# A change to a kernel

A Trainium2 kernel in Tile. Each change is traced through the code before it is run; then its result is given, and at the end why.

## The inputs

From the reference program:

~~~python
D_MODEL = 1024
BATCH = 1
SEQ = 256
DEPTH = 2
GRID_W = 64
CTX_LEN = 256
D_FF = ((8 * D_MODEL // 3 + 255) // 256) * 256
HALF_STEP = 0.5
N_MOD = 9
RMS_EPS = 1e-6
NEG_INF = -1e30
CONV_CH = D_MODEL // 4
CONV_K = 3
POOL_CH = D_MODEL // 4
POOL_WINDOWS = (2, 4, 8, 16)
POOL_GROUP = POOL_CH // 4
NA_HEAD_DIM = 64
NA_CH = D_MODEL // 2
NA_HEADS = NA_CH // NA_HEAD_DIM
NA_KH_MAX = 8
NA_KW = 16
NA_QC = 16
NA_KB = NA_QC + NA_KW - 1
D_MIX = CONV_CH + POOL_CH + NA_CH
OFF_B = CONV_CH
OFF_C = 2 * CONV_CH
OFF_P = 3 * CONV_CH
OFF_Q = 3 * CONV_CH + POOL_CH
OFF_K = OFF_Q + NA_CH
OFF_V = OFF_K + NA_CH
D_IN = OFF_V + NA_CH
HEAD_DIM = 64
SWA_Q_HEADS = 8
SWA_KV_HEADS = 2
SWA_WINDOW = 128
SB_HEADS = 8
SB_Q_BLOCK = 128
MOBA_HEADS = 8
MOBA_BLOCK = 256
MOBA_TOPK = 3
MOBA_Q_CHUNK = 16
BRANCH_WIDTH = 512
N_BRANCHES = 3
D_FF_2 = 2816
CONV_WIDTH = 3
ROPE_THETA = 10000.0
D_IN_2 = sum(IN_SIZES)
_drawn_inputs = setup_inputs
def setup_inputs(seed=0):
    out = dict(first_inputs(seed))
    for name, value in second_inputs(seed + 1).items():
        if name != "x":
            out[name + "_2"] = value
    return out
def setup_inputs(seed=0):
    import zlib
    import numpy as np
    out = dict(_drawn_inputs(seed))
    spreads = {}
    factors = {'b_mod': 2.696,
     'norm_g': 3.592,
     'rpb': 8.0,
     'norm_mix_2': 3.762,
     'sinks_2': 7.261,
     'norm_ffn_2': 2.798,
     'conv_b_2': 5.707,
     'norm_final_2': 2.822}
    for name, (base, spread) in spreads.items():
        noise = np.random.default_rng([zlib.crc32(name.encode()), seed]).standard_normal(out[name].shape)
        drawn = base * np.exp(spread * noise) if base else spread * noise
        out[name] = __import__('jax').numpy.asarray(drawn.astype(out[name].dtype))
    for name, factor in factors.items():
        out[name] = (out[name] * factor).astype(out[name].dtype)
    return out
~~~

## The kernel

This version passes the check below. Parts that the changes do not touch are left out, as marked.

~~~python
import numpy as np
import concourse.bacc as bacc
import concourse.bass as bass
import concourse.tile as tile
from concourse import mybir
from concourse.bass_utils import run_bass_kernel_spmd
F32 = mybir.dt.float32
BF16 = mybir.dt.bfloat16
F32R = mybir.dt.float32r
AF = mybir.ActivationFunctionType
ALU = mybir.AluOpType
AX = mybir.AxisListType
S = 256
KT = 8
FT = 22
HFT = 11
EPS = 1e-6
BIG = 1e30
HUGE = 3.0e38
FILL = (2, 3, 4, 5, 6, 7, 8, 9, 10, 12, 14, 16, 19, 20, 21, 22, 23, 24, 25, 26, 27, 28, 29, 31)
FINE = {("ffn_w_in", 0), ("ffn_w_in", 1), ("w_in", 4), ("w_in", 5), ("w_up", 0), ("w_up", 1), ("w_up", 2), ("w_in_2", 0), ("w_in_2", 1)}
WINDOWS = (2, 4, 8, 16)
PARAMS = (
    ("b_mod", 144), ("norm_g", 48), ("conv_w", 12), ("pool_scale", 4), ("final_g", 8),
    ("norm_mix", 16), ("b_gate", 48), ("sinks", 16), ("norm_ffn", 16), ("conv_w2", 264),
    ("conv_b2", 88), ("norm_final", 8),
)
NPAR = sum(n for _, n in PARAMS)
class Slots:
    def __init__(self):
        self.pools, self.idle, self.held = [], [], {}
    def add(self, pool, n):
        self.idle += range(len(self.pools), len(self.pools) + n)
        self.pools += [pool] * n
    def get(self, shape, dt, name):
        i = self.idle.pop(0)
        a = self.pools[i].tile(shape, dt, tag=f"a{i}", bufs=1, name=name)
        self.held[id(a)] = (i, a)
        return a
    def free(self, *tiles):
        for a in tiles:
            self.idle.append(self.held.pop(id(a))[0])
class Kernel:
    def __init__(self, tc, t, out):
        self.tc, self.nc, self.t, self.out = tc, tc.nc, t, out
        self.steps, self.ticks = [], 0
        self.chain, self.chained, self.table, self.last = False, None, None, None
        self.order, self.ready, self.begun, self.used = self.chunks(), [], 0, 0
    def tmp(self, n=512):
        return self.tp.tile([128, n], F32, tag="t", name="t")
    def act(self, dt=F32, name="act", n=512):
        return self.slots.get([128, n], dt, name)
    def bank(self, tag):
        return self.pp[tag].tile([128, 512], F32, tag="pt" if tag == "o" else tag, name=tag)
    @staticmethod
    def chunks():
        def ffn(l, s, n):
            a = [[("ffn_w_in", l, s, hf * HFT + j) for j in range(HFT)] for hf in range(2)]
            if n == 512:
                return sum(([*a[hf], *(("ffn_w_out", l, s, hf, m) for m in range(KT))] for hf in range(2)), [])
            return a[0] + a[1] + [("ffn_w_out", l, s, hf, m) for m in range(KT) for hf in range(2)]
        def mix(l):
            return [("w_in", l, c) for c in (4, 5, 6, 7, 8, 9, 3, 2, 0, 1)] + [("w_out", l, c) for c in range(4)]
        out = ffn(0, 0, 512) + mix(0) + ffn(0, 1, 512) + ffn(1, 0, 512) + mix(1) + ffn(1, 1, 256)
        for L in range(2):
            out += [("w_in_2", L, c) for c in range(27)] + [("w_branch", L, b, h) for b in range(3) for h in range(2)]
            out += [("w_out_2", L, c) for c in range(4)] + [("w_up", L, j) for j in range(FT)]
            out += [("w_down", L, hf, m) for m in range(KT) for hf in range(2)]
        return out
    def load(self, ap, n, between=None):
        nc = self.nc
        raw = self.wp.tile([128, 2048], F32, tag="raw", name="raw")
        if between is None:
            self.loaded = nc.sync.dma_start(raw[:, :n], ap)
        else:
            nc.sync.dma_start(raw[:, :n // 2], ap[:, :n // 2])
            between()
            nc.sync.dma_start(raw[:, n // 2:n], ap[:, n // 2:])
        return raw
    def split(self, hi, lo, src):
        self.nc.scalar.activation(hi, src, AF.Copy)
        self.nc.vector.tensor_sub(lo, src, hi.bitcast(F32))
    def weights(self, *key):
        assert self.order[self.used] == key, (key, self.order[self.used])
        while len(self.ready) < 2 and self.begun < len(self.order):
            self.ready.append(self.begin(*self.order[self.begun]))
            self.begun += 1
        self.used += 1
        return self.ready.pop(0)
    def begin(self, name, *at, halves=None):
        ap = self.t[name][at]
        n = ap.shape[-1]
        pieces = 4 if (name, at[-1]) in FINE else 2
        raw = self.load(ap, n, halves)
        hi = self.wp2.tile([128, 2048], F32R, tag="whi", name="whi")
        lo = self.wp2.tile([128, 2048], F32R, tag="wlo", name="wlo")
        step = n // 128 // pieces * 128
        for p in range(pieces):
            c = slice(p * step, (p + 1) * step if p < pieces - 1 else n)
            self.split(hi[:, c], lo[:, c], raw[:, c])
        return hi, lo
    def mm(self, *a, **k):
        i = self.nc.tensor.matmul(*a, **k)
        if self.chain:
            if self.chained is not None:
                self.after(i, self.chained)
            self.chained = i
    def mm3(self, ps, a, b, first, last):
        mm = self.mm
        mm(ps, a[0], b[0], start=first, stop=False)
        mm(ps, a[0], b[1], start=False, stop=False)
        mm(ps, a[1], b[0], start=False, stop=last)
    def w_at(self, w, kt, width, lo, n=128):
        c = kt * width + lo
        return w[0][:, c:c + n], w[1][:, c:c + n]
    def project(self, w, width, cols, ops, n):
        banks = [self.bank("mm") for _ in cols]
        k = len(ops)
        for i in range(k):
            for ps, c in zip(banks, cols):
                self.mm3(ps[:, :n], self.w_at(w, i, width, c), ops[i], i == 0, i == k - 1)
            if i in (k // 2 - 1, k - 1):
                self.tick()
        return banks
    def project_tok(self, w, width, c0, ops, tts):
        banks = [self.bank("mm") for _ in tts]
        k = len(ops)
        for ps, tt in zip(banks, tts):
            for i in range(k):
                a = tuple(o[:, tt * 128:tt * 128 + 128] for o in ops[i])
                self.mm3(ps[:, :256], a, self.w_at(w, i, width, c0, 256), i == 0, i == k - 1)
        return banks
    def squares(self, X, n):
        nc = self.nc
        acc = self.tmp()
        for kt in range(KT):
            sq = self.tmp() if kt else acc
            nc.scalar.activation(sq[:, :n], X[kt][:, :n], AF.Square)
            if kt:
                nc.vector.tensor_add(acc[:, :n], acc[:, :n], sq[:, :n])
        return acc
    def sums(self, ps, acc, n):
        for i in range(n // 128):
            self.nc.tensor.matmul(ps[:, i:i + 1], acc[:, i * 128:i * 128 + 128], self.ones[:, 0:1], start=True, stop=True)
    def rsqrt(self, ps, nt):
        nc = self.nc
        r = self.sp.tile([128, 4], F32, tag="r", name="r")
        nc.vector.tensor_scalar(r[:, :nt], ps[:, :nt], 1.0 / 1024.0, EPS, op0=ALU.mult, op1=ALU.add)
        self.power = nc.gpsimd.tensor_tensor(r[:, :nt], r[:, :nt], self.mhalf[:, :nt], op=ALU.pow)
        return r
    def spread(self, r, nt):
        nc = self.nc
        ps = self.bank("sc")
        for i in range(nt):
            nc.tensor.transpose(ps[:, i * 128:i * 128 + 128], r[:, i:i + 1].to_broadcast([128, 128]), self.ident)
        rb = self.rbp.tile([128, self.rbn], F32, tag="rb", name="rb")
        nc.vector.tensor_copy(rb[:, :nt * 128], ps[:, :nt * 128])
        return rb
    def stats(self, X, n, at=(0, 0)):
        acc = self.squares(X, n)
        def ms():
            ps = self.bank("pt")
            self.sums(ps, acc, n)
            self.r = self.rsqrt(ps, n // 128)
        def over():
            self.rb = self.spread(self.r, n // 128)
        self.later(at, ms, over)
    def later(self, at, *steps):
        self.steps, self.ticks = list(zip(at, steps)), -1
        self.tick()
    def tick(self):
        self.ticks += 1
        while self.steps and self.steps[0][0] <= self.ticks:
            self.steps.pop(0)[1]()
    def modnorm(self, l, i, n, nd):
        nc = self.nc
        pre = []
        segs = range(n // 256)
        for kt in range(KT):
            hi, lo = self.act(F32R, "xhi", 516), self.act(F32R, "xlo", 516)
            for r in range(nd // 256):
                c = slice(r * 258, r * 258 + 256)
                x = self.X[kt][:, r * 256:r * 256 + 256]
                sc = self.mod(l, i + 1, kt, r)
                nc.scalar.activation(hi[:, c], x, AF.Copy, scale=sc)
                nc.vector.scalar_tensor_tensor(out=lo[:, c], in0=x, scalar=sc, in1=hi[:, c].bitcast(F32), op0=ALU.mult, op1=ALU.subtract)
                self.split(hi[:, r * 258 + 256:r * 258 + 258], lo[:, r * 258 + 256:r * 258 + 258], self.M[l][i][kt // 2][:, :, kt % 2])
# ... lines 188 to 190 left out
        def normed():
            for kt in range(KT):
                t = self.act(name="n")
                nc.vector.tensor_tensor(t[:, :n], self.X[kt][:, :n], self.rb[:, :n], op=ALU.mult)
                for r in segs:
                    c = slice(r * 256, r * 256 + 256)
                    if r and kt % 2:
                        nc.vector.tensor_scalar(t[:, c], t[:, c], self.mod(l, i + 1, kt, r), self.mod(l, i, kt, r), op0=ALU.mult, op1=ALU.add)
                    else:
                        nc.scalar.activation(t[:, c], t[:, c], AF.Identity, bias=self.mod(l, i, kt, r), scale=self.mod(l, i + 1, kt, r))
                hi, lo = self.act(F32R, "hhi"), self.act(F32R, "hlo")
                self.split(hi[:, :n], lo[:, :n], t[:, :n])
                self.slots.free(t)
                ops.append((hi, lo))
        return pre, ops, normed
    def first_gates(self, finish):
        nc = self.nc
        pre, W, G, T, ops = [], [], [], [], []
        cols = (0, 128)
        def scaled(hf):
            for kt in range(4 * hf, 4 * hf + 4):
                hi, lo = self.act(F32R, "xhi"), self.act(F32R, "xlo")
                for r in range(2):
                    c = slice(r * 256, r * 256 + 256)
                    x, sc = self.X[kt][:, c], self.mod(0, 1, kt, r)
                    nc.scalar.activation(hi[:, c], x, AF.Copy, scale=sc)
                    nc.vector.scalar_tensor_tensor(out=lo[:, c], in0=x, scalar=sc, in1=hi[:, c].bitcast(F32), op0=ALU.mult, op1=ALU.subtract)
                pre.append((hi, lo))
        def products(w, banks, kts):
            for i in kts:
                for k, ps in enumerate(banks):
                    self.mm3(ps, self.w_at(w, i, 256, cols[k]), pre[i], i == 0, i == KT - 1)
        def normalized(banks):
            Y = []
            for ps in banks:
                y = self.act(name="y")
                nc.vector.tensor_mul(y, ps, rb)
                Y.append(y)
            G.append(Y)
        def load(hf):
            x = self.t["x"][hf]
            if hf:
                nc.sync.dma_start(self.X4[hf], x)
                W.append(self.begin(*self.order[hf]))
            else:
                nc.sync.dma_start(self.X4[0][:, 0:2], x[:, 0:2])
                W.append(self.begin(*self.order[0], halves=lambda: nc.sync.dma_start(self.X4[0][:, 2:4], x[:, 2:4])))
        def square(hf):
            sq = [self.act(name="sq") for _ in range(4 if hf else 2)]
            for i, kt in enumerate(range(4 * hf, 4 * hf + 4)):
                x, d = self.X[kt], sq[min(i, len(sq) - 1)]
                if hf == 0:
                    nc.gpsimd.tensor_tensor(d, x, x, op=ALU.mult)
                else:
                    nc.scalar.activation(d, x, AF.Square)
                if i:
                    eng = nc.vector if hf else nc.gpsimd
                    eng.tensor_tensor(sq[0], sq[0], d, op=ALU.add)
            return sq
        self.chain = True
        first, second = ([self.bank("mm") for _ in range(2)] for _ in range(2))
        self.mod_first(1, 0)
        load(0)
        scaled(0)
        s0 = square(0)
        products(W[0], first, (0, 1))
        self.mod_first(1, 1)
        products(W[0], first, (2, 3))
        load(1)
        s1 = square(1)
        scaled(1)
        products(W[0], first, (4, 5))
        self.mod_first(0, 0)
        products(W[0], first, (6,))
        ps = self.bank("pt")
        for i in range(4):
            for a in (s0, s1):
                self.mm(ps[:, i:i + 1], a[0][:, i * 128:i * 128 + 128], self.ones[:, 0:1], start=a is s0, stop=a is s1)
        self.slots.free(*s0, *s1)
        r = self.rsqrt(ps, 4)
        products(W[0], first, (7,))
        products(W[1], second, (0, 1))
        rb = self.spread(r, 4)
        normalized(first)
        self.mod_first(0, 1)
        products(W[1], second, (2, 3, 4))
        sh = self.act(name="sh")
        sv = sh[:, :256].rearrange("p (k c) -> p k c", c=32)
        nc.gpsimd.memset(sh[:, :256], 0.0)
        for q in range(4):
            nc.vector.tensor_copy(sv[:, 2 * q:2 * q + 2, 0:2], self.M[0][0][q].rearrange("p r k -> p k r"))
        o = self.bank("o")
        for j in range(2):
            for b in range(2):
                for kt in range(KT):
                    p = kt % 4
                    self.mm(o[32 * p:32 * p + 32, j * 256:j * 256 + 256], sv[:, kt, :], W[j][b][:, kt * 256:kt * 256 + 256].bitcast(F32),
                            start=b == 0 and kt < 4, stop=b == 1 and kt >= 4, tile_position=(0, 32 * p))
        oc = self.act(name="oc")
        nc.vector.tensor_copy(oc, o)
        products(W[1], second, (5, 6, 7))
        self.chain = False
        self.ready.append(self.begin(*self.order[2]))
        self.begun, self.used = 3, 2
        normalized(second)
        ps = self.bank("pt")
        for k in range(4):
            nc.tensor.transpose(ps[:, k * 128:k * 128 + 128], oc[:, k * 128:k * 128 + 128], self.ident)
        self.slots.free(oc)
        bias = self.sp.tile([128, 4, 2], F32, tag="pb", name="pb")
        nc.vector.tensor_reduce(bias, ps.rearrange("p (k a c) -> p k c a", k=4, a=4)[:, :, 0:2, :], axis=AX.X, op=ALU.add)
        bias = bias.rearrange("p k c -> p (k c)")
        for x in pre:
            self.slots.free(*x)
        self.slots.free(sh)
        for j, (g, y) in enumerate(G):
            for r in range(2):
# ... lines 308 to 311 left out
            finish(g)
            self.slots.free(g, y)
        for kt in range(KT):
            t = self.act(name="n")
            nc.vector.tensor_mul(t, self.X[kt], rb)
# ... lines 317 to 320 left out
            self.split(hi, lo, t)
            self.slots.free(t)
            ops.append((hi, lo))
        return ops
    def project_pre(self, w, cols, pre, ns):
        banks = [[self.bank("mm") for _ in range(ns)] for _ in cols]
        for r in range(ns):
            for bs, c in zip(banks, cols):
                for i in range(KT):
                    e = slice(r * 258, r * 258 + 258)
                    self.mm3(bs[r][:, :258], self.w_at(w, i, 256, c), (pre[i][0][:, e], pre[i][1][:, e]), i == 0, i == KT - 1)
                self.tick()
        return banks
    def residual(self, m, ps, l, i, n):
        for r in range(n // 256):
            c = slice(r * 256, r * 256 + 256)
            self.nc.vector.scalar_tensor_tensor(
                out=self.X[m][:, c], in0=ps[:, c], scalar=self.mod(l, i, m, r), in1=self.X[m][:, c],
                op0=ALU.mult, op1=ALU.add)
    def mod_tile(self, l, i, q):
        h = self.Mt.setdefault((l, i, q // 2), None)
        if h is None:
            h = self.Mt[l, i, q // 2] = self.cp.tile([128, 2, 2, 2], F32, name=f"m{l}_{i}_{q // 2}")
        return h[:, q % 2]
    def mod_chunk(self, l, i, q):
        nc = self.nc
        raw = self.load(self.t["w_mod"][l * 9 + i - 2, q], 2048)
        m = self.mod_tile(l, i, q)
        for kk in range(2):
            c = l * 72 + i * 8 + 2 * q + kk
            for r in range(2):
                w = raw[:, kk * 1024:kk * 1024 + 1024]
                nc.vector.tensor_tensor_reduce(out=w if r else self.junk, in0=w, in1=self.cb[:, r, :], scale=1.0,
                                               scalar=self.par["b_mod"][:, c:c + 1], op0=ALU.mult, op1=ALU.add, accum_out=m[:, r, kk:kk + 1])
        self.mod_done(l, i, q, m)
    def mod_done(self, l, i, q, m):
        nc = self.nc
        if i % 3 == 1:
            c = (l * 3 + i // 3) * 8 + 2 * q
            for r in range(2):
                nc.vector.scalar_tensor_tensor(out=m[:, r, :], in0=m[:, r, :], scalar=1.0, in1=self.par["norm_g"][:, c:c + 2], op0=ALU.add, op1=ALU.mult)
        elif i in (2, 8):
            nc.vector.tensor_scalar_mul(m, m, 0.5)
        self.M[l][i][q] = m
    def mod_first(self, i, hf):
        nc = self.nc
        ps = self.bank("sc")
        for kh in range(2):
            raw = self.load(self.t["w_mod0"][i, hf, kh], 2048)
            for kk in range(4):
                kt = 4 * kh + kk
                for p in range(4):
                    self.mm(ps[32 * p:32 * p + 32, :128], self.cs[:, kt, :], raw[:, kk * 512 + p * 128:kk * 512 + p * 128 + 128],
                                     start=(kt == 0), stop=(kt == KT - 1), tile_position=(0, 32 * p))
        a, b = self.tmp(128), self.tmp(128)
        nc.scalar.activation(a[:, :128], ps[:, :128], AF.Copy)
        nc.vector.transpose(b[:, :128], a[:, :128])
        b = b[:, :128].rearrange("p (k r) -> p r k", r=32)
        for qq in range(2):
            q = 2 * hf + qq
            m = self.mod_tile(0, i, q)
            c = i * 8 + 2 * q
            for r in range(2):
                nc.vector.tensor_add(m[:, r, :], b[:, r, 2 * qq:2 * qq + 2], self.par["b_mod"][:, c:c + 2])
            self.mod_done(0, i, q, m)
    def mod(self, l, i, kt, r):
        return self.M[l][i][kt // 2][:, r, kt % 2:kt % 2 + 1]
    def ffn1(self, l, s, i, n, fill):
        nc, t = self.nc, self.t
        fill = list(fill)
        first = l == s == 0
        npre = 512 // n
        at = [0]
        held = []
        def step():
            if fill and (n == 256 or at[0] in FILL):
                self.mod_chunk(*fill.pop(0))
            at[0] += 1
        def early():
            return [self.project_pre(self.weights("ffn_w_in", l, s, j), (0, 128), pre, n // 256) for j in range(npre)]
        def gate(j):
            g = self.tmp()
            if j < npre and not first:
                y = self.tmp()
                pa, pb = banks[j]
                for r in range(n // 256):
                    c = slice(r * 256, r * 256 + 256)
                    bias = self.sp.tile([128, 2], F32, tag="pb", name="pb")
# ... lines 409 to 414 left out
            else:
                if j == npre and not first:
                    normed()
                w = self.weights("ffn_w_in", l, s, j)
# ... lines 419 to 421 left out
            finish(g)
            if j == npre - 1 and not first:
                for x in pre:
                    self.slots.free(*x)
            if j == FT - 1:
                for x in ops:
                    self.slots.free(*x)
            step()
        def finish(g):
            if n == 512:
                hi, lo = self.act(F32R, "ghi"), self.act(F32R, "glo")
                held.extend((hi, lo))
            else:
                hl = self.act(F32R, "ghl")
                hi, lo = hl[:, :256], hl[:, 256:]
                held.append(hl)
            self.split(hi[:, :n], lo[:, :n], g[:, :n])
            G.append((hi[:, :n], lo[:, :n]))
        def down(m, hfs, G):
            ps = self.bank("mm")
            k = 0
            for hf in hfs:
                w = self.weights("ffn_w_out", l, s, hf, m)
                for jj in range(HFT):
                    self.mm3(ps[:, :n], self.w_at(w, jj, 128, 0), G[k], k == 0, k == len(G) - 1)
                    k += 1
                step()
            self.residual(m, ps, l, i + 2, n)
        G = []
        if first:
            ops = self.first_gates(finish)
            self.tables()
            at[0] = 2
        else:
            pre, ops, normed = self.modnorm(l, i, n, n)
            banks = early()
        for hfs in ([[0], [1]] if n == 512 else [[0, 1]]):
            for hf in hfs:
                for jj in range(HFT):
                    if hf or jj > 1 or not first:
                        gate(hf * HFT + jj)
            for m in range(KT):
                down(m, hfs, G)
            self.slots.free(*held)
            held.clear()
            G.clear()
        assert not fill
    def after(self, a, b):
        self.tc.add_manual_dep(a.ins, b.ins.name, mybir.DependencyInfo(mybir.DependencyClass.NoSync, mybir.DependencyReason.DATA), reason="table")
    def preload(self, name):
        i = self.nc.scalar.preload_act_table_set(name)
        if self.last is not None:
            self.after(i, self.last)
        self.table = i
    def tabled(self, i):
        self.after(i, self.table)
        self.last = i
        return i
    def softmax_tail(self, s, n, nmx, cols=None):
        nc = self.nc
        ss = self.sp.tile([128, 1], F32, tag="ss", name="ss")
        self.tabled(nc.scalar.activation(s[:, :n], s[:, :n], AF.Exp, bias=nmx, scale=-1.0, accum_out=ss))
        nc.vector.reciprocal(ss, ss)
        m = cols or n
        nc.vector.tensor_scalar_mul(s[:, :m], s[:, :m], ss)
    def bias1(self, l, h):
        nc = self.nc
        a = self.act(name="tb")
        tb = a[:, :384].rearrange("p (a b) -> p a b", b=64)
        self.after(nc.gpsimd.dma_start(tb, self.t["rpb"][l, h]), self.power)
        nc.gpsimd.tensor_tensor(tb, self.colmask[:, None, :].to_broadcast([128, 6, 64]), tb, op=ALU.subtract)
        return tb, a
    def attn1(self, q, k, tbs):
# ... lines 495 to 498 left out
        pts = [self.ptp.tile([128, 4, 256], F32, tag="ptw", name="ptw") for _ in range(2)]
        for qt in range(2):
# ... lines 501 to 504 left out
            for a, sc in enumerate(scs):
                s = self.swp.tile([128, 512], F32, tag="s", name="s")
                nmx = self.sp.tile([128, 2], F32, tag="nmx", name="nmx")
                if ctx:
                    nc.vector.tensor_reduce(nmx[:, 1:2], sc[:, :256], axis=AX.X, op=ALU.min)
                    ss = self.sp.tile([128, 1], F32, tag="ss", name="ss")
# ... lines 511 to 527 left out
    def mix1(self, l, fill=()):
# ... lines 529 to 532 left out
        def sl(n):
            return [(a[:, :n], b[:, :n]) for a, b in ops]
        self.preload("exp_and_others")
        Q, K = [], []
        V = [self.act(name="v") for _ in range(4)]
        banks = [b for c in ((4, 5) if last else (4,)) for b in self.project_pre(self.weights("w_in", l, c), (0, 128), pre, ns)]
        for bs in banks:
            q = self.act(name="q")
            for r, ps in enumerate(bs):
                e = slice(r * 256, r * 256 + 256)
                bias = self.sp.tile([128, 2], F32, tag="pb", name="pb")
# ... lines 544 to 564 left out
        def sums(m):
            v, su3 = Z[m]
            self.pool_sums(v, ns, m, su3)
            nc.gpsimd.tensor_tensor(su3, su3, self.invcnt[:, m, None, :].to_broadcast([128, ns, 256]), op=ALU.mult)
            nc.gpsimd.tensor_tensor(su3, su3, v[:, :ns, 8:264], op=ALU.subtract)
        tbs = [[self.bias1(l, h) for h in range(2)]]
        SU, Z = [], []
        for m, ps in enumerate(self.project(self.weights("w_in", l, 3), 256, (0, 128), sl(n1), n1)):
            v = self.zp.tile([128, 2, 272], F32, tag="z", name="z")
# ... lines 574 to 604 left out
        C = []
        for ps in self.project(self.weights("w_in", l, 2), 256, (0, 128), sl(n1), n1):
# ... lines 607 to 609 left out
        Y = []
        for m, ps in enumerate(self.project(self.weights("w_in", l, 0), 256, (0, 128), sl(n1), n1)):
            z = self.zp.tile([128, 2, 272], F32, tag="z", name="z")
# ... lines 613 to 622 left out
        for m, ps in enumerate(self.project(self.weights("w_in", l, 1), 256, (0, 128), sl(n1), n1)):
# ... lines 624 to 644 left out
    def pool_sums(self, v, ns, m, dst):
        add = lambda o, a, b: self.nc.gpsimd.tensor_tensor(o, a, b, op=ALU.add)
        new = lambda: self.zp.tile([128, 2, 272], F32, tag="zs", name="zs")
# ... lines 648 to 659 left out
        add(dst[hi], s8[hi, :ns, 4:260], s8[hi, :ns, 12:268])
    def pair2(self, one, first, second):
        scs = [self.bank("sc") for _ in range(2)]
        for o, n, (a, ca), (b, cb) in (first, second):
            for h, sc in enumerate(scs):
                r = slice(64 * h, 64 * h + 64)
                self.nc.tensor.matmul(sc[:, o:o + n], a[r, ca:ca + 128], b[r, cb:cb + n], start=True, stop=True)
        return [one(sc, h) for h, sc in enumerate(scs)]
    def softmax2(self, sc, mask0, mask1, sink):
        nc = self.nc
        pp = self.bank("pt")
        s = self.swp.tile([128, 388], F32, tag="s", name="s")
        nmx = self.sp.tile([128, 2], F32, tag="nmx", name="nmx")
# ... lines 673 to 684 left out
        pt = self.ptp.tile([128, 384], F32, tag="ptw", name="ptw")
        nc.scalar.activation(pt, pp[:, :384], AF.Copy)
        return pt
    def stick2(self, z):
        nc = self.nc
        l1p = self.swp.tile([128, 388], F32, tag="s", name="s")[:, :384]
# ... lines 691 to 693 left out
        nl = self.swp.tile([128, 388], F32, tag="nl", name="nl")[:, :384]
# ... lines 695 to 705 left out
        pt = self.ptp.tile([128, 384], F32, tag="ptw", name="ptw")
# ... lines 707 to 710 left out
    def pv2(self, pts, v, cols):
        nc = self.nc
        o = self.bank("o")
        for a in range(2):
            nc.tensor.matmul(o[64 * a:64 * a + 64, 0:256], v[0][:, cols[a]:cols[a] + 64], pts[a][:, 0:256], start=True, stop=False, tile_position=(0, 64 * a), skip_group_check=True)
        for a in range(2):
            nc.tensor.matmul(o[64 * a:64 * a + 64, 128:256], v[1][:, cols[a]:cols[a] + 64], pts[a][:, 256:384], start=False, stop=True, tile_position=(0, 64 * a), skip_group_check=True)
        hl = self.act(F32R, "ohl")
        self.split(hl[:, :256], hl[:, 256:], o[:, :256])
        return hl
    def rope(self, ps, cos, sin, dst):
        nc = self.nc
        rot = self.tmp(256)
        for b in range(4):
            nc.scalar.activation(rot[32 * b:32 * b + 32, :256], ps[32 * (b ^ 1):32 * (b ^ 1) + 32, :256], AF.Copy)
        nc.vector.tensor_mul(dst, ps[:, :256], cos)
        nc.vector.tensor_mul(rot[:, :256], rot[:, :256], sin)
        nc.vector.tensor_add(dst, dst, rot[:, :256])
    def xg(self, g):
        nc = self.nc
        ops = []
        for kt in range(KT):
            hl = self.act(F32R, "xg")
            sc = g[:, kt:kt + 1]
            nc.scalar.activation(hl[:, :256], self.X[kt][:, :256], AF.Copy, scale=sc)
            nc.vector.scalar_tensor_tensor(out=hl[:, 256:], in0=self.X[kt][:, :256], scalar=sc, in1=hl[:, :256].bitcast(F32), op0=ALU.mult, op1=ALU.subtract)
            ops.append(hl)
        return ops
    def edge(self):
        nc, X, P = self.nc, self.X, self.par
        fg = P["final_g"]
        fm = self.sp.tile([128, 8], F32, tag="fm", name="fm")
        nc.vector.tensor_mul(fm, fg, P["norm_mix"][:, 0:8])
        ops = self.xg(fm)
        fsq = self.sp.tile([128, 8], F32, tag="fsq", name="fsq")
        nc.vector.tensor_mul(fsq, fg, fg)
        plain, scaled = self.tmp(), self.tmp()
        for kt in range(KT):
# ... lines 749 to 755 left out
        def ms():
            ps = self.bank("pt")
            self.sums(ps, scaled, 256)
            self.sums(ps[:, 2:4], plain, 256)
            rr = self.sp.tile([128, 4], F32, tag="r", name="rr")
            nc.vector.tensor_scalar(rr[:, 0:2], ps[:, 2:4], EPS / 1024.0, EPS * EPS, op0=ALU.mult, op1=ALU.add)
            nc.vector.scalar_tensor_tensor(out=rr[:, 0:2], in0=ps[:, 0:2], scalar=1.0 / 1024.0, in1=rr[:, 0:2], op0=ALU.mult, op1=ALU.add)
            nc.gpsimd.tensor_tensor(rr[:, 0:2], rr[:, 0:2], self.mhalf[:, 0:2], op=ALU.pow)
            self.r, self.r1 = rr, self.rsqrt(ps[:, 2:4], 2)
        def over():
            self.rb = self.spread(self.r, 2)
            self.rb1 = self.spread(self.r1, 2)
        self.later((2, 3), ms, over)
        def close():
            for kt in range(KT):
                x = X[kt][:, :256]
                nc.vector.scalar_tensor_tensor(out=x, in0=x, scalar=fg[:, kt:kt + 1], in1=self.rb1[:, :256], op0=ALU.mult, op1=ALU.mult)
        return ops, close
    def layer2(self, L):
        nc, t, X = self.nc, self.t, self.X
        P = self.par
# ... lines 777 to 781 left out
        nsink = self.sp.tile([128, 8], F32, tag="nsink", name="nsink")
        nc.vector.tensor_scalar_mul(nsink, P["sinks"][:, L * 8:L * 8 + 8], -1.0)
        held = []
        halves = lambda tiles: [(a[:, :256], a[:, 256:]) for a in tiles]
        def proj(c):
            return self.project(self.weights("w_in_2", L, c), 256, (0, 128), halves(ops), 256)
        def pair(c, f, banks=None):
            a = self.act(name="qk")
            for i, ps in enumerate(banks or proj(c)):
                f(ps, a[:, i * 256:i * 256 + 256])
            held.append(a)
            return [a[:, :256], a[:, 256:]]
        def toks(cs):
            V = [self.act(name="v") for _ in range(2)]
            held.extend(V)
            for i, c in enumerate(cs):
                w = self.weights("w_in_2", L, c)
                for tt, ps in enumerate(self.project_tok(w, 256, 0, halves(ops), range(2))):
                    nc.scalar.activation(V[tt][:, i * 256:i * 256 + 256], ps[:, :256], AF.Copy, scale=r[:, tt:tt + 1])
            return V
# ... lines 802 to 808 left out
        for nm, tab, sc in (("cq", self.cos, -0.125), ("sq", self.sin, -0.125), ("ck", self.cos, 1.0), ("sk", self.sin, 1.0)):
            x = self.tb2.tile([128, 256], F32, tag=nm, name=nm)
            nc.vector.scalar_tensor_tensor(out=x, in0=rb, scalar=sc, in1=tab, op0=ALU.mult, op1=ALU.mult)
            tabs[nm] = x
        QA = pair(0, ropeq, early[0]) + pair(1, ropeq, early[1])
# ... lines 814 to 816 left out
        KA = kv[:, :256]
# ... lines 818 to 826 left out
        VA = [kv[:, 256:384], kv[:, 384:512]]
        O = []
# ... lines 829 to 836 left out
        QB = pair(3, plainq) + pair(4, plainq)
        KB = pair(5, plaink) + pair(6, plaink)
        VB = toks((7, 8))
# ... lines 840 to 844 left out
        QC = pair(9, ropeq) + pair(10, ropeq)
        KC = pair(11, ropek) + pair(12, ropek)
        VC = toks((13, 14))
# ... lines 848 to 854 left out
        gates = []
# ... lines 856 to 899 left out
        def normed(kt):
            h = self.act(name="n")
            nc.vector.scalar_tensor_tensor(out=h[:, :256], in0=X[kt][:, :256], scalar=g[:, kt:kt + 1], in1=rb, op0=ALU.mult, op1=ALU.mult)
            hl = self.act(F32R, "h")
            self.split(hl[:, :256], hl[:, 256:], h[:, :256])
            self.slots.free(h)
            ops.append(hl)
        G = []
# ... lines 908 to 943 left out
    def tables(self):
        nc, t, c1 = self.nc, self.t, self.c1
        self.slots.free(self.cs_tile)
        raw = self.load(t["c"].partition_broadcast(128), 2048)
        self.tabled(nc.scalar.activation(self.cb.rearrange("p a b -> p (a b)"), raw, AF.Silu))
        k1 = c1.tile([128, 64 + 512 + 512], F32, name="k1")
        loaded = self.loaded
        self.after(nc.sync.dma_start(k1, t["k1"]), loaded)
        self.colmask = k1[:, 0:64]
        self.invcnt = k1[:, 64:576].rearrange("p (a b) -> p a b", a=2)
        self.poolw = k1[:, 576:].rearrange("p (l m q) -> p l m q", l=2, m=2)
        self.zeros = c1.tile([128, 1], F32, name="zeros")
        nc.gpsimd.memset(self.zeros, 0.0)
    def run(self):
        tc, nc, t = self.tc, self.nc, self.t
        PS = bass.MemoryType.PSUM
        pool = tc.tile_pool
        with pool(name="const", bufs=1) as cp, pool(name="small", bufs=4) as sp, pool(name="raw", bufs=3) as wp, \
                pool(name="wsplit", bufs=2) as wp2, pool(name="pmm", bufs=4, space=PS) as pmm, \
                pool(name="psc", bufs=2, space=PS) as psc, pool(name="ppt", bufs=2, space=PS) as ppt, \
                pool(name="x", bufs=1) as xp, pool(name="act", bufs=1) as ap:
            self.cp, self.sp, self.wp, self.wp2 = cp, sp, wp, wp2
            self.pp = {"mm": pmm, "sc": psc, "pt": ppt, "o": ppt}
            par = cp.tile([128, NPAR], F32, name="par")
            self.par, o = {}, 0
            for nm, n in PARAMS:
                self.par[nm] = par[:, o:o + n]
                o += n
            self.ident = cp.tile([128, 128], F32, name="ident")
            self.ones = cp.tile([128, 1], F32, name="ones")
            self.mhalf = cp.tile([128, 4], F32, name="mhalf")
# ... lines 975 to 977 left out
            self.X4 = [xp.tile([128, 4, 512], F32, name=f"x{k}") for k in range(2)]
            self.X = [self.X4[k // 4][:, k % 4, :] for k in range(KT)]
            self.Mt = {}
            self.M = [{i: {} for i in range(9)} for _ in range(2)]
            self.slots = Slots()
            self.slots.add(ap, 40)
            with pool(name="t1", bufs=3) as tp, pool(name="s1", bufs=4) as swp, \
                    pool(name="pt1", bufs=2) as ptp, pool(name="z1", bufs=2) as zp, \
# ... lines 986 to 988 left out
                self.cb = c1.tile([128, 2, 1024], F32, name="cb")
                cpk = c1.tile([128, 8, 2], F32, name="cpk")
                nc.sync.dma_start(cpk, t["c2"])
                nc.sync.dma_start(par, t["par"])
                self.c1 = c1
                self.cs_tile = cs = self.act(name="cs")
                self.cs = cs[:, :256].rearrange("p (k c) -> p k c", c=32)
                nc.gpsimd.memset(self.cs, 0.0)
                self.preload("silu_and_others")
                self.tabled(nc.scalar.activation(self.cs[:, :, 0:2], cpk, AF.Silu))
                self.junk = c1.tile([128, 1024], BF16, name="junk")
                mods = lambda l, ii: [(l, i, q) for i in ii for q in range(4)]
                self.ffn1(0, 0, 0, 512, mods(0, (2, 4, 3, 5, 7, 6)))
                self.mix1(0)
# ... lines 1003 to 1006 left out
            with pool(name="act2", bufs=1) as ap2, pool(name="t2", bufs=6) as tp, pool(name="s2", bufs=3) as swp, \
# ... lines 1008 to 1012 left out
                k2 = c2.tile([128, 512 + 128 * 3 + 512], F32, name="k2")
# ... lines 1014 to 1017 left out
                self.tmp = lambda n=256: tp.tile([128, 256], F32, tag="t", name="t")
# ... lines 1019 to 1021 left out
                self.sums(ps, self.squares(self.X, 256), 256)
                banks = [self.bank("mm") for _ in range(4)]
                for kt in range(KT):
                    x = self.act(name="x")[:, :256]
                    nc.scalar.activation(x, self.X[kt][:, :256], AF.Copy, scale=self.par["norm_final"][:, kt:kt + 1])
                    for tt in range(2):
                        c = tt * 256 + kt % 2 * 128
                        nc.tensor.transpose(banks[kt // 2][:, c:c + 128], x[:, tt * 128:tt * 128 + 128], self.ident)
                r = self.rsqrt(ps, 2)
                for h in range(2):
                    for tt in range(2):
                        a = self.act(name="out")
                        for b in range(2):
                            d, y, sc = a[:, b * 256:b * 256 + 256], banks[2 * h + b][:, tt * 256:tt * 256 + 256], r[:, tt:tt + 1]
                            if b:
                                nc.scalar.activation(d, y, AF.Copy, scale=sc)
                            else:
                                nc.vector.tensor_scalar_mul(d, y, sc)
                        nc.sync.dma_start(self.out[0, tt * 128:tt * 128 + 128, h * 512:h * 512 + 512], a)
def pack(i):
    f = np.float32
    A = {k: np.asarray(v) for k, v in i.items()}
    p = {}
    p["c"] = np.concatenate([A["c"][0], A["c_ctx"]])[None]
    p["x"] = np.concatenate([A["x"][0], A["ctx"][0]], 0).T.reshape(2, 4, 128, 512).transpose(0, 2, 1, 3)
    w = A["w_mod"].reshape(2, 1024, 9, 4, 2, 128)
    p["w_mod"] = w.transpose(0, 2, 3, 5, 4, 1).reshape(18, 4, 128, 2048)[2:]
    w = A["w_mod"][0, :, :2048].reshape(2, 4, 128, 2, 2, 4, 4, 32)
    p["w_mod0"] = w.transpose(3, 4, 0, 2, 1, 6, 5, 7).reshape(2, 2, 2, 128, 2048)
    p["c2"] = np.stack([A["c"][0], A["c_ctx"]], -1).reshape(8, 128, 2).transpose(1, 0, 2)
    w = A["ffn_w_in"].reshape(2, 2, 8, 128, 2, 22, 128)
    p["ffn_w_in"] = w.transpose(0, 1, 5, 3, 2, 4, 6).reshape(2, 2, 22, 128, 2048)
    w = A["ffn_w_out"].reshape(2, 2, 2, 11, 128, 8, 128)
    p["ffn_w_out"] = w.transpose(0, 1, 2, 5, 4, 3, 6).reshape(2, 2, 2, 8, 128, 1408)
    cols = lambda w, n: w.reshape(2, -1, 128, w.shape[-1] // n, n).transpose(0, 3, 2, 1, 4).reshape(2, w.shape[-1] // n, 128, -1)
    p["w_in"] = cols(A["w_in"], 256)
    p["w_out"] = cols(A["w_out"], 256)
    pw = np.zeros((128, 2, 2, 128), f)
    for l in range(2):
        for g in range(4):
            o = 64 * (g % 2)
            pw[o:o + 64, l, g // 2, o:o + 64] = A["pool_w"][l, g]
    qc, kc = np.arange(64)[:, None], np.arange(64)[None, :]
    off = np.clip(kc - qc + 15, 0, 30)
    rows = np.stack([np.arange(6) + 5, np.arange(6) + 4])
    tb = A["rpb"][:, :, rows[:, None, :, None], off[None, :, None, :]]
    p["rpb"] = tb.reshape(2, 8, 128, 6, 64)
    cstart = np.clip(qc - 8, 0, 48)
    ok = (kc >= cstart) & (kc < cstart + 16)
    colmask = np.tile(np.where(ok, f(0), f(BIG)), (2, 1))
    tt = np.arange(S)
    ic = np.zeros((128, 2, S), f)
    for g, wd in enumerate(WINDOWS):
        lo, hi = np.clip(tt - wd // 2, 0, S), np.clip(tt + wd - 1 - wd // 2 + 1, 0, S)
        ic[64 * (g % 2):64 * (g % 2) + 64, g // 2, :] = (f(1) / (hi - lo).astype(f))[None]
    p["k1"] = np.concatenate([colmask, ic.reshape(128, 512), pw.reshape(128, 512)], 1)
    p["ident"] = np.eye(128, dtype=f)
    head = np.arange(512).reshape(2, 4, 64).transpose(1, 0, 2).reshape(-1)
    w = A["w_in_2"]
    w = np.concatenate([w[:, :, head], w[:, :, 512:]], -1)
    p["w_in_2"] = cols(w, 256)
    w = np.concatenate([A["w_branch_2"][:, :1, head, :], A["w_branch_2"][:, 1:]], 1)
    p["w_branch"] = w.reshape(2, 3, 4, 128, 2, 512).transpose(0, 1, 4, 3, 2, 5).reshape(2, 3, 2, 128, 2048)
    p["w_out_2"] = cols(A["w_out_2"], 256)
    w = A["w_up_2"].reshape(2, 8, 128, 2, 22, 128)
    p["w_up"] = w.transpose(0, 4, 2, 1, 3, 5).reshape(2, 22, 128, 2048)
    w = A["w_down_2"].reshape(2, 2, 11, 128, 8, 128)
    p["w_down"] = w.transpose(0, 1, 4, 3, 2, 5).reshape(2, 2, 8, 128, 1408)
    vec = lambda a: a.reshape(-1, 128).T
    vals = {
        "b_mod": vec(A["b_mod"]), "norm_g": vec(A["norm_g"]), "conv_w": vec(A["conv_w"]), "pool_scale": vec(A["pool_scale"]),
        "final_g": vec(A["final_g"]), "norm_mix": vec(A["norm_mix_2"]), "b_gate": vec(A["b_gate_2"]),
        "sinks": np.broadcast_to(A["sinks_2"].reshape(1, 16), (128, 16)), "norm_ffn": vec(A["norm_ffn_2"]),
        "conv_w2": vec(A["conv_w_2"]), "conv_b2": vec(A["conv_b_2"]), "norm_final": vec(A["norm_final_2"]),
    }
    p["par"] = np.concatenate([vals[n] for n, _ in PARAMS], 1)
    a, b = np.arange(128)[:, None], np.arange(128)[None, :]
    causal = np.where(b <= a, f(0), f(BIG))
    upper = np.where(b > a, f(0), f(BIG))
    past = (a < b).astype(f)
    tri = np.where(a > b, f(-1), f(0))
    inv = (f(10000.0) ** (-np.arange(0, 64, 2, dtype=f) / f(64))).astype(f)
    ang = np.arange(S, dtype=f)[None, :] * inv[:, None]
    cos = np.tile(np.cos(ang), (4, 1))
    sn = np.sin(ang)
    sin = np.tile(np.concatenate([-sn, sn], 0), (2, 1))
    p["k2"] = np.concatenate([np.zeros((128, 128), f), causal, upper, causal, past, tri, -np.ones((128, 128), f), cos, sin], 1)
    return {k: np.ascontiguousarray(v, dtype=f) for k, v in p.items()}
def kernel(**inputs):
    arrays = pack(inputs)
    nc = bacc.Bacc("TRN2", target_bir_lowering=False, num_devices=1)
    t = {}
    for n, a in arrays.items():
        t[n] = nc.dram_tensor(f"in_{n}", a.shape, F32, kind="ExternalInput").ap()
    out = nc.dram_tensor("out0", (1, S, 1024), F32, kind="ExternalOutput").ap()
    with tile.TileContext(nc) as tc:
        Kernel(tc, t, out).run()
    r = run_bass_kernel_spmd(nc, [{f"in_{n}": a for n, a in arrays.items()}], core_ids=[0])
    return r.results[0]["out0"]
~~~

## The check

Each version is built for the chip and then run in the instruction-level simulator with its race detector on. The run must end, and the outputs must be finite and agree with the reference within bounds. A version can fail by a data race, a semaphore race, a deadlock, NaN or inf, wrong values, a read of memory that it has not written, or a refusal by the build. The simulator fills memory that was never written with NaN and refuses most reads of bytes that still belong to an earlier tile. Tile gives a tile its slot at its first write; tiles of one tag take their slots in the order in which the code first writes them, while other ready work may be reordered; a deadlock over slots is found when the kernel is built. The race detector takes semaphore waits and drains, with what follows from them, as order. Queue order serves between TensorE's matmuls and transposes, except in the row-tile case below; on another engine it does not order a compute instruction's write after an earlier compute instruction's read, whatever the distance. It also counts as data races, when nothing orders them, two engines on one PSUM bank and 32-partition quadrant, reads included; two matmuls from different row tiles of one tiling mode into one bank and quadrant; and two Pool instructions in which different Q7 cores both read or both write the same 16 partitions, the cores being counted from each operand's start partition. A wait on an engine's compute instruction covers its earlier compute instructions. Most reads of SBUF or PSUM bytes last written under another tensor's name are refused, padding included.

## Change 1, to the kernel above

~~~diff
--- before.py
+++ after.py
@@ -45,6 +45,7 @@
         self.tc, self.nc, self.t, self.out = tc, tc.nc, t, out
         self.steps, self.ticks = [], 0
         self.chain, self.chained, self.table, self.last = False, None, None, None
+        self.queued, self.line = False, None
         self.order, self.ready, self.begun, self.used = self.chunks(), [], 0, 0
     def tmp(self, n=512):
         return self.tp.tile([128, n], F32, tag="t", name="t")
@@ -71,12 +72,18 @@
         nc = self.nc
         raw = self.wp.tile([128, 2048], F32, tag="raw", name="raw")
         if between is None:
-            self.loaded = nc.sync.dma_start(raw[:, :n], ap)
+            self.loaded = self.dma(raw[:, :n], ap)
         else:
-            nc.sync.dma_start(raw[:, :n // 2], ap[:, :n // 2])
-            between()
-            nc.sync.dma_start(raw[:, n // 2:n], ap[:, n // 2:])
+            self.dma(raw[:, :n // 2], ap[:, :n // 2])
+            between(lambda: self.dma(raw[:, n // 2:n], ap[:, n // 2:]))
         return raw
+    def dma(self, dst, src):
+        i = self.nc.sync.dma_start(dst, src)
+        if self.queued:
+            if self.line is not None:
+                self.after(i, self.line)
+            self.line = i
+        return i
     def split(self, hi, lo, src):
         self.nc.scalar.activation(hi, src, AF.Copy)
         self.nc.vector.tensor_sub(lo, src, hi.bitcast(F32))
@@ -227,14 +234,14 @@
                 nc.vector.tensor_mul(y, ps, rb)
                 Y.append(y)
             G.append(Y)
-        def load(hf):
-            x = self.t["x"][hf]
-            if hf:
-                nc.sync.dma_start(self.X4[hf], x)
-                W.append(self.begin(*self.order[hf]))
-            else:
-                nc.sync.dma_start(self.X4[0][:, 0:2], x[:, 0:2])
-                W.append(self.begin(*self.order[0], halves=lambda: nc.sync.dma_start(self.X4[0][:, 2:4], x[:, 2:4])))
+        def load_x(hf):
+            for k in (0, 2):
+                self.dma(self.X4[hf][:, k:k + 2], self.t["x"][hf][:, k:k + 2])
+        def load_mod(ap):
+            tiles = [self.act(name="wm") for _ in range(8)]
+            for w, a in zip(tiles, ap):
+                self.dma(w, a)
+            return tiles
         def square(hf):
             sq = [self.act(name="sq") for _ in range(4 if hf else 2)]
             for i, kt in enumerate(range(4 * hf, 4 * hf + 4)):
@@ -247,48 +254,63 @@
                     eng = nc.vector if hf else nc.gpsimd
                     eng.tensor_tensor(sq[0], sq[0], d, op=ALU.add)
             return sq
+        def shifts(j):
+            for b in range(2):
+                for kt in range(KT):
+                    p = kt % 4
+                    self.mm(o[32 * p:32 * p + 32, j * 256:j * 256 + 256], sv[:, kt, :], W[j][b][:, kt * 256:kt * 256 + 256].bitcast(F32),
+                            start=b == 0 and kt < 4, stop=b == 1 and kt >= 4, tile_position=(0, 32 * p))
         self.chain = True
         first, second = ([self.bank("mm") for _ in range(2)] for _ in range(2))
-        self.mod_first(1, 0)
-        load(0)
+        self.queued = True
+        wm = load_mod(self.t["w_mod1"][0])
+        load_x(0)
+        rest = []
+        for j in range(2):
+            W.append(self.begin(*self.order[j], halves=rest.append))
+        wm2 = load_mod(self.t["w_mod1"][1])
+        load_x(1)
+        for f in rest:
+            f()
+        self.mod_first(1, wm, range(4))
+        self.slots.free(*wm)
         scaled(0)
         s0 = square(0)
-        products(W[0], first, (0, 1))
-        self.mod_first(1, 1)
-        products(W[0], first, (2, 3))
-        load(1)
+        products(W[0], first, range(4))
+        products(W[1], second, (0, 1))
+        self.mod_first(1, wm2, range(4, 8))
+        self.slots.free(*wm2)
+        wm = [load_mod(self.t["w_mod0"][hf]) for hf in range(2)]
+        self.queued = False
+        products(W[1], second, (2, 3))
+        scaled(1)
         s1 = square(1)
-        scaled(1)
         products(W[0], first, (4, 5))
-        self.mod_first(0, 0)
-        products(W[0], first, (6,))
         ps = self.bank("pt")
         for i in range(4):
             for a in (s0, s1):
                 self.mm(ps[:, i:i + 1], a[0][:, i * 128:i * 128 + 128], self.ones[:, 0:1], start=a is s0, stop=a is s1)
         self.slots.free(*s0, *s1)
         r = self.rsqrt(ps, 4)
-        products(W[0], first, (7,))
-        products(W[1], second, (0, 1))
+        products(W[0], first, (6, 7))
+        products(W[1], second, (4,))
         rb = self.spread(r, 4)
         normalized(first)
-        self.mod_first(0, 1)
-        products(W[1], second, (2, 3, 4))
+        products(W[1], second, (5,))
+        self.mod_first(0, wm[0] + wm[1], range(8))
+        self.slots.free(*wm[0], *wm[1])
         sh = self.act(name="sh")
         sv = sh[:, :256].rearrange("p (k c) -> p k c", c=32)
         nc.gpsimd.memset(sh[:, :256], 0.0)
         for q in range(4):
             nc.vector.tensor_copy(sv[:, 2 * q:2 * q + 2, 0:2], self.M[0][0][q].rearrange("p r k -> p k r"))
         o = self.bank("o")
-        for j in range(2):
-            for b in range(2):
-                for kt in range(KT):
-                    p = kt % 4
-                    self.mm(o[32 * p:32 * p + 32, j * 256:j * 256 + 256], sv[:, kt, :], W[j][b][:, kt * 256:kt * 256 + 256].bitcast(F32),
-                            start=b == 0 and kt < 4, stop=b == 1 and kt >= 4, tile_position=(0, 32 * p))
+        products(W[1], second, (6,))
+        shifts(0)
+        products(W[1], second, (7,))
+        shifts(1)
         oc = self.act(name="oc")
         nc.vector.tensor_copy(oc, o)
-        products(W[1], second, (5, 6, 7))
         self.chain = False
         self.ready.append(self.begin(*self.order[2]))
         self.begun, self.used = 3, 2
@@ -362,26 +384,27 @@
         elif i in (2, 8):
             nc.vector.tensor_scalar_mul(m, m, 0.5)
         self.M[l][i][q] = m
-    def mod_first(self, i, hf):
-        nc = self.nc
+    def mod_first(self, i, W, kts):
+        nc = self.nc
+        n = 32 * len(kts)
+        per = 512 // n
         ps = self.bank("sc")
-        for kh in range(2):
-            raw = self.load(self.t["w_mod0"][i, hf, kh], 2048)
-            for kk in range(4):
-                kt = 4 * kh + kk
-                for p in range(4):
-                    self.mm(ps[32 * p:32 * p + 32, :128], self.cs[:, kt, :], raw[:, kk * 512 + p * 128:kk * 512 + p * 128 + 128],
-                                     start=(kt == 0), stop=(kt == KT - 1), tile_position=(0, 32 * p))
-        a, b = self.tmp(128), self.tmp(128)
-        nc.scalar.activation(a[:, :128], ps[:, :128], AF.Copy)
-        nc.vector.transpose(b[:, :128], a[:, :128])
-        b = b[:, :128].rearrange("p (k r) -> p r k", r=32)
-        for qq in range(2):
-            q = 2 * hf + qq
+        for kt in range(KT):
+            for p in range(4):
+                w = W[(4 * kt + p) // per]
+                c = p % per * n
+                self.mm(ps[32 * p:32 * p + 32, :n], self.cs[:, kt, :], w[:, c:c + n],
+                        start=(kt == 0), stop=(kt == KT - 1), tile_position=(0, 32 * p))
+        a, b = self.tmp(n), self.tmp(n)
+        nc.scalar.activation(a[:, :n], ps[:, :n], AF.Copy)
+        nc.vector.transpose(b[:, :n], a[:, :n])
+        b = b[:, :n].rearrange("p (k r) -> p r k", r=32)
+        for k in range(0, len(kts), 2):
+            q = kts[k] // 2
             m = self.mod_tile(0, i, q)
             c = i * 8 + 2 * q
             for r in range(2):
-                nc.vector.tensor_add(m[:, r, :], b[:, r, 2 * qq:2 * qq + 2], self.par["b_mod"][:, c:c + 2])
+                nc.vector.tensor_add(m[:, r, :], b[:, r, k:k + 2], self.par["b_mod"][:, c:c + 2])
             self.mod_done(0, i, q, m)
     def mod(self, l, i, kt, r):
         return self.M[l][i][kt // 2][:, r, kt % 2:kt % 2 + 1]
@@ -1046,8 +1069,10 @@
     p["x"] = np.concatenate([A["x"][0], A["ctx"][0]], 0).T.reshape(2, 4, 128, 512).transpose(0, 2, 1, 3)
     w = A["w_mod"].reshape(2, 1024, 9, 4, 2, 128)
     p["w_mod"] = w.transpose(0, 2, 3, 5, 4, 1).reshape(18, 4, 128, 2048)[2:]
-    w = A["w_mod"][0, :, :2048].reshape(2, 4, 128, 2, 2, 4, 4, 32)
-    p["w_mod0"] = w.transpose(3, 4, 0, 2, 1, 6, 5, 7).reshape(2, 2, 2, 128, 2048)
+    w = A["w_mod"][0, :, 1024:2048].reshape(8, 128, 2, 4, 4, 32)
+    p["w_mod1"] = w.transpose(2, 0, 1, 4, 3, 5).reshape(2, 8, 128, 512)
+    w = A["w_mod"][0, :, :1024].reshape(8, 128, 8, 2, 2, 32)
+    p["w_mod0"] = w.transpose(0, 3, 1, 4, 2, 5).reshape(2, 8, 128, 512)
     p["c2"] = np.stack([A["c"][0], A["c_ctx"]], -1).reshape(8, 128, 2).transpose(1, 0, 2)
     w = A["ffn_w_in"].reshape(2, 2, 8, 128, 2, 22, 128)
     p["ffn_w_in"] = w.transpose(0, 1, 5, 3, 2, 4, 6).reshape(2, 2, 22, 128, 2048)
~~~

### Trace

1. Hunks in order.
   - `__init__`: adds `self.queued, self.line`.
   - `load`: DMAs go through a new `dma`. The `between` branch now issues only the first half and hands `between` a callable for the second half.
   - `dma`: issues on the sync queue and, while `queued`, adds an edge to the previous DMA.
   - `first_gates` helpers: `load` becomes `load_x` and `load_mod` (8 `act` slots per call); `shifts(j)` is factored out.
   - `first_gates` body: new order of DMAs, weights, `mod_first`, `products` and `shifts`; touches slots a0 to a39, tags `raw`, `whi`, `wlo`, `t`, and banks `mm`, `sc`, `pt`.
   - `mod_first(i, W, kts)`: takes resident tiles, width `n = 32 * len(kts)`, bank `sc`.
   - `pack`: `w_mod0` re-laid and `w_mod1` added, each `[2, 8, 128, 512]`.

2. Pack against `mod_first`, half width. For `range(4)`, n = 128 and per = 4, so `(4 * kt + p) // per` = kt and c = p * 128. `w_mod1` after `transpose(2, 0, 1, 4, 3, 5)` has axes (half, kt, partition, p, k, 32), so tile kt holds column p*128 + k*32 + j. Trip kt=0, p=0 reads tile 0, columns 0:128. Trip kt=3, p=2 reads tile 3, columns 256:384. Trip kt=7, p=3 reads tile 7, columns 384:512. The original column is half*512 + k*128 + p*32 + j, which is channel 32p + j of block k. The 32x32 block transpose puts it at partition 32p + j, column k*32 + r. The layout agrees.

3. Full width. For `range(8)`, n = 256 and per = 2, so the tile is 2*kt + p//2 and c = (p%2)*256. `w_mod0` after `transpose(0, 3, 1, 4, 2, 5)` has axes (kt, P, partition, p', k, 32), flattened to 16 tiles indexed 2*kt + P. Trip kt=7, p=3 reads tile 15, columns 256:512. `wm[0] + wm[1]` supplies 16 tiles in that order. The q values are `kts[k] // 2` = 0..3, and for `range(4, 8)` they are 2 and 3. `self.tmp(256)` stays within the default width of 512. Indices close.

4. Do 40 slots suffice? Held counts: `cs` 1; `wm` 9; `wm2` 17; `wm` freed 9; `scaled(0)` 17; `s0` 19; `wm2` freed 11; two `load_mod` 27; `scaled(1)` 35; `s1` 39. The peak is 39 of 40, then `free(*s0, *s1)` gives 33. `idle.pop(0)` never meets an empty list.

5. Could slot reuse close a cycle with the DMA chain? FIFO slots: `wm` takes 1..8, `wm2` 9..16, `scaled(0)` 17..24, `s0` 25 and 26, and the later 16 tiles take 27..39 and then 1, 2, 3. Only the DMAs into 1, 2, 3 wait for earlier users, namely the matmuls of `self.mod_first(1, wm, range(4))`. Their own DMAs are the first eight in the chain. The chain points backward in code order, so this reuse makes no cycle.

6. Closures and banks. `shifts` names `o` and `sv`, bound in `first_gates` before `shifts(0)` runs, so the names resolve. In `shifts`, each j uses its own 256 columns, and j = 0 has ended before j = 1 starts its groups in the same bank and quadrant, so a start there cuts off no open sum. The PSUM skill page names that hazard only for groups open at once. The `products` calls cover `W[0]` as 0..3, 4..5, 6..7 and `W[1]` as 0..1, 2..3, 4, 5, 6, 7, so each start and stop falls once.

7. Scales. `scaled(0)` reads `self.mod(0, 1, kt, r)` for kt 0..3, that is q 0 and 1, set by the first `mod_first`. `scaled(1)` follows the second, which sets q 2 and 3. `x` is written by `load_x(0)` and `load_x(1)`, two slices each, before these reads. Nothing remains open here.

8. The split load: who writes `raw[:, 1024:2048]` before its first read? The call is `W.append(self.begin(*self.order[j], halves=rest.append))`. `begin` is not in the diff and runs `raw = self.load(ap, n, halves)` with n = 2048. In `load`, `self.dma(raw[:, :n // 2], ap[:, :n // 2])` writes columns 0:1024. Then `between(lambda: self.dma(raw[:, n // 2:n], ap[:, n // 2:]))` is `rest.append(lambda)`, which stores the callable and issues nothing. `load` returns.

9. `begin` goes straight on to its splits. For j = 0 the key is `("ffn_w_in", 0, 0, 0)`, so `(name, at[-1])` is in `FINE`; pieces = 4 and step = 2048 // 128 // 4 * 128 = 512. Trip p=0 reads `raw[:, 0:512]`, written. Trip p=1 reads 512:1024, written. Trip p=2 runs `self.split(hi[:, c], lo[:, c], raw[:, c])` on 1024:1536, and p=3 on 1536:2048. No DMA to those columns exists yet in the traced code. For j = 1, `("ffn_w_in", 1)` is also in `FINE`, with the same four trips.

10. Does the later issue rescue the reads? `for f in rest: f()` stands after both `begin` calls, `load_mod` and `load_x(1)`. Tile takes its dependencies from the order of accesses in the code, so the second-half DMA is a write after the splits' reads. It is made to wait for them, not they for it. The old form called `between()` and then issued the second DMA inside `load`, before `begin` split anything; that order is gone.

11. What lies in those columns? The `raw` pool has 3 slots, and these are its first two tiles in `first_gates`, since `mod_first` no longer calls `load`. The printed lines of `run` before `ffn1` allocate no `raw` tile either, though some lines of `run` are left out. The upper half of each tile thus holds memory the kernel has not written: NaN in the simulator. The ScalarE copy and the VectorE subtract read it whatever the schedule. `hi` and `lo` columns 1024:2048 feed `products` for kt 4..7 and the `shifts` matmuls, so NaN would also spread to the output.

12. Forecast. Layout, slots, banks and chain order hold up. The certain fault on every schedule is the split of `raw[:, 1024:2048]` ahead of its only DMA. It is met at the first weight chunk, as a read of bytes never written, before the NaN it would carry reaches a result. The version is expected to fail by that read, with NaN as the nearest alternative label.

Verdict before the run: it reads memory that it has not written, or goes out of bounds (chance of passing: 3 in 100).

### Result

The version read memory that it had not written, or went out of bounds.

~~~text
RuntimeError: Attempt to read data for sbuf tensor raw_140 (id: 24) accessed memory that's uninitialized
~~~

## Trying a fix

Steps 8 to 10 already found it: `begin` splits `raw[:, 1024:2048]` while the DMA for those columns sits unissued in `rest`. The message's `raw_140` matches such a `raw` tile. The upper splits must follow the deferred DMA, so they belong in the same callback.

~~~diff
--- before.py
+++ after.py
@@ -99,11 +99,20 @@
         n = ap.shape[-1]
         pieces = 4 if (name, at[-1]) in FINE else 2
-        raw = self.load(ap, n, halves)
+        late = []
+        raw = self.load(ap, n, None if halves is None else late.append)
         hi = self.wp2.tile([128, 2048], F32R, tag="whi", name="whi")
         lo = self.wp2.tile([128, 2048], F32R, tag="wlo", name="wlo")
         step = n // 128 // pieces * 128
-        for p in range(pieces):
-            c = slice(p * step, (p + 1) * step if p < pieces - 1 else n)
-            self.split(hi[:, c], lo[:, c], raw[:, c])
+        def cut(ps):
+            for p in ps:
+                c = slice(p * step, (p + 1) * step if p < pieces - 1 else n)
+                self.split(hi[:, c], lo[:, c], raw[:, c])
+        now = pieces if halves is None else pieces // 2
+        cut(range(now))
+        if halves is not None:
+            def finish():
+                late[0]()
+                cut(range(now, pieces))
+            halves(finish)
         return hi, lo
     def mm(self, *a, **k):
~~~

Pieces 0 and 1 read columns 0:1024, already loaded; `finish` issues the other DMA before pieces 2 and 3 read it. Both callbacks run before any `products` or `shifts` call, so `hi` and `lo` are complete in code order. No tile is added: two of three `raw` slots and both `whi` and `wlo` slots are in use. DMA edges still point backward. The main risk is a fault further on that the early stop hid. Chance of passing: 85 in 100.

The patched version passed the check.

The run confirms that the patch cures the fault in the simulator; the patched version was not run on a chip. Nothing of the change is given up: the DMAs keep their order, and the lower halves are still split early. Issuing the second DMA inside `load`, as the kernel before the change did, would also supply the reads, but it would undo the order that the change gives to the DMAs. The run does not test the change's other hunks one by one.

## Why change 1 failed

Tile orders accesses as the code writes them, so a DMA traced after a read of its destination becomes a write that waits for that read and cannot supply it. In the kernel before the change, `between()` ran and the second DMA was issued inside `load`, before any split.

A chip would be harmed as well (not run): the code has the weights' second half arrive after it was split, so `hi` and `lo` would hold stale bytes there.

The trace in hindsight. The forecast was right, by the right cause; steps 8 to 10 decided it. The result settles the uninitialized read. The patched version keeps the same `mod_first`, pack layout, slots and `shifts`, so its pass agrees with steps 2 to 7 in the simulator. Step 11 rested partly on left-out lines of `run` for which tiles of tag `raw` come first.

To carry over. When a change moves a write later in the code, for example a DMA stored in a callback, check that every read meant to use its bytes is traced after the place where the write is finally issued.
